# A change to a kernel

A Trainium2 kernel in Tile. Each change is traced through the code before it is run; then its result is given, and at the end why.

## The inputs

From the reference program:

~~~python
D_MODEL = 2048
BATCH = 1
SEQ = 512
DEPTH = 1
D_MIX = D_MODEL
D_HGRN = D_MIX // 2
HGRN_HEAD = 128
HGRN_HEADS = D_HGRN // HGRN_HEAD
HGRN_CHUNK = 64
D_ATTN = D_MIX - D_HGRN
ATTN_HEAD = 64
ATTN_HEADS = D_ATTN // ATTN_HEAD
DILATED_PATTERNS = ((128, 1), (512, 4), (2048, 16))
NORM_EPS = 1e-6
SPLIT_WIDTHS = (D_HGRN, D_HGRN, D_HGRN, D_HGRN, D_ATTN, D_ATTN, D_ATTN, D_ATTN)
D_IN = sum(SPLIT_WIDTHS)
_first_inputs = first_inputs
_narrow_inputs = first_inputs
D_MIX_2 = D_MODEL
D_SGU = D_MIX_2 // 2
D_NA = D_MIX_2 - D_SGU
SGU_CHUNK = 128
SGU_GROUP = 128
SGU_GROUPS = D_SGU // SGU_GROUP
NA_HEAD_DIM = 64
NA_HEADS = D_NA // NA_HEAD_DIM
GRID_W = 64
NA_KH_MAX = 8
NA_KW = 16
NA_QC = 16
NA_KC = NA_QC + NA_KW
IN_SPLITS = (D_SGU, 2 * D_SGU, 3 * D_SGU, 3 * D_SGU + D_NA, 3 * D_SGU + 2 * D_NA, 3 * D_SGU + 3 * D_NA)
D_IN_2 = 3 * D_SGU + 4 * D_NA
DEEPNORM_ALPHA = (2 * DEPTH) ** 0.25
DEEPNORM_BETA = (8 * DEPTH) ** -0.25
ADA_SCALE = 0.1
LN_EPS = 1e-5
def setup_inputs(seed=0):
    out = dict(first_inputs(seed))
    for name, value in second_inputs(seed + 1).items():
        if name != "x":
            out[name + "_2"] = value
    for name, value in third_inputs(seed + 2).items():
        if name != "x":
            out[name + "_3"] = value
    return out
def setup_inputs(seed=0):
    import zlib
    import numpy as np
    out = dict(_drawn_inputs(seed))
    spreads = {}
    factors = {'gdn_norm_gain_3': 3.31}
    for name, (base, spread) in spreads.items():
        noise = np.random.default_rng([zlib.crc32(name.encode()), seed]).standard_normal(out[name].shape)
        drawn = base * np.exp(spread * noise) if base else spread * noise
        out[name] = __import__('jax').numpy.asarray(drawn.astype(out[name].dtype))
    for name, factor in factors.items():
        out[name] = (out[name] * factor).astype(out[name].dtype)
    return out
~~~

## The kernel

This version passes the check below. Parts that the changes do not touch are left out, as marked.

~~~python
import math
from collections import deque
from contextlib import ExitStack
import numpy as np
import concourse.bass as bass
import concourse.tile as tile
from concourse import mybir
F32 = mybir.dt.float32
F32R = mybir.dt.float32r
U32 = mybir.dt.uint32
I32 = mybir.dt.int32
AF = mybir.ActivationFunctionType
OP = mybir.AluOpType
AX = mybir.AxisListType.X
P = 128
T = 512
D = 2048
KT = D // P
BIG = 1.0e30
EPS = 1e-6
LN_EPS = 1e-5
NW = 5
SLOTS = {"y": 20, "e": 7, "w": 9}
WIDTH1, WIDTH2, WIDTH3 = 2, 2, 6
INV_STEPS = 16
FIRST1 = (8, 16, 0, 24)
FIRST2 = (8, 0, 16, 9)
FIRST3 = (50, 51, 52, 53)
GATES = 8
ALPHA = 2.0 ** 0.25
class Kernel:
    def __init__(self, ctx, tc, A, outs, stop=99):
        self.tc, self.nc, self.A, self.O, self.stop = tc, tc.nc, A, outs, stop
        nc = self.nc
        self.cp = ctx.enter_context(tc.tile_pool(name="cp", bufs=1))
        self.ap = ctx.enter_context(tc.tile_pool(name="ap", bufs=32))
        self.wp = ctx.enter_context(tc.tile_pool(name="wp", bufs=3))
        self.tp = ctx.enter_context(tc.tile_pool(name="tp", bufs=4))
        self.sp = ctx.enter_context(tc.tile_pool(name="sp", bufs=4))
        self.pm = ctx.enter_context(tc.tile_pool(name="pm", bufs=4, space=bass.MemoryType.PSUM))
        self.px = ctx.enter_context(tc.tile_pool(name="px", bufs=4, space=bass.MemoryType.PSUM))
        self.dp = ctx.enter_context(tc.tile_pool(name="dp", bufs=1, space=bass.MemoryType.DRAM))
        self.gp = ctx.enter_context(tc.tile_pool(name="gp", bufs=1))
        self.kp = ctx.enter_context(tc.tile_pool(name="kp", bufs=1))
        self.n = 0
        self.bgq = []
        C = self.A["const"]
        self.cst = self.cp.tile([P, C.shape[1]], F32, name="cst")
        nc.scalar.dma_start(self.cst, C)
        off = CONST_OFF
        self.ident = self.cst[:, off["ident"]:off["ident"] + P]
        self.mask_h = self.cst[:, off["mask_h"]:off["mask_h"] + P].bitcast(U32)
        self.par = self.cp.tile([P, self.A["par"].shape[1]], F32, name="par")
        nc.sync.dma_start(self.par, self.A["par"])
        self.ones = self.cp.tile([P, P], F32, name="ones")
        nc.vector.memset(self.ones, 1.0)
        self.nhalf = self.cp.tile([P, 32], F32, name="nhalf")
        nc.vector.memset(self.nhalf, -0.5)
        self.mask_na = self.cst[:, off["mask_na"]:off["mask_na"] + 96]
        self.mod2 = self.cp.tile([P, 48], F32, name="mod2")
        self.mod3 = self.cp.tile([P, 48], F32, name="mod3")
        self.triu = self.cst[:, off["triu"]:off["triu"] + P]
        self.later = self.cst[:, off["later"]:off["later"] + P]
        self.mask_c = self.cst[:, off["mask_c"]:off["mask_c"] + 2 * P]
        self.gld = self.dp.tile([2 * KT, P, T], F32, name="gld")
        self.reld = self.dp.tile([16, P, 384], F32, name="reld")
        self.res = self.dp.tile([KT, P, T], F32, name="res")
    def col(self, name, k=0, n=1):
        o = PAR_OFF[name] + k
        return self.par[:, o:o + n]
    def t(self, tag="w"):
        self.n += 1
        return self.tp.tile([P, T], F32, name=f"t{self.n}", tag=tag, bufs=SLOTS[tag])
    def y(self):
        return self.t("y")
    def e(self):
        return self.t("e")
    def a(self):
        self.n += 1
        return self.ap.tile([P, T], F32R, name=f"a{self.n}", tag="a")
    def k(self, tag):
        self.n += 1
        return self.kp.tile([P, T], F32, name=f"{tag}_{self.n}", tag=tag)
    def s(self, n=32):
        self.n += 1
        return self.sp.tile([P, 32], F32, name=f"s{self.n}", tag="s", bufs=24)[:, :n]
    def x(self):
        self.n += 1
        return self.px.tile([P, T], F32, name=f"x{self.n}", tag="x")
    def act(self, out, in_, fn=AF.Copy, **kw):
        return self.nc.scalar.activation(out, in_, fn, **kw)
    def tt(self, out, a, b, op=OP.mult):
        return self.nc.vector.tensor_tensor(out, a, b, op)
    def stt(self, out, a, s, b, op0=OP.mult, op1=OP.mult):
        return self.nc.vector.scalar_tensor_tensor(out, a, s, b, op0=op0, op1=op1)
    def ts(self, out, a, s1, s2=None, op0=OP.mult, op1=OP.add):
        if s2 is None:
            return self.nc.vector.tensor_scalar(out, a, s1, None, op0)
        return self.nc.vector.tensor_scalar(out, a, s1, s2, op0, op1)
    def mm(self, out, l, r, start=True, stop=True):
        return self.nc.tensor.matmul(out, l, r, start=start, stop=stop, skip_group_check=True)
    def tr4(self, src):
        b = self.x()
        for p in range(4):
            self.nc.tensor.transpose(b[:, p * P:(p + 1) * P], src[:, p * P:(p + 1) * P], self.ident)
        return b
    def rsqrt_cols(self, out, ss, scale, eps):
        n = out.shape[-1]
        u = self.s(n)
        self.ts(u, ss, scale, eps)
        self.nc.gpsimd.tensor_tensor(out, u, self.nhalf[:, :n], OP.pow)
    def bcast_cols(self, cols):
        dg = self.t()
        for j in range(4):
            self.ts(dg[:, j * P:(j + 1) * P], self.ident, cols[:, j:j + 1])
        b = self.x()
        self.mm(b, self.ones, dg)
        return b
    def wchunk(self, src, n=1024, bg=True, piece=512):
        nc = self.nc
        self.n += 1
        raw = self.wp.tile([P, 1024], F32, name=f"wr{self.n}", tag="wr", bufs=3)
        nc.sync.dma_start(raw[:, :n], src)
        out = []
        for o in range(0, n, piece):
            m = min(piece, n - o)
            hi = self.wp.tile([P, 512], F32R, name=f"wh{self.n}_{o}", tag="wh", bufs=NW)
            lo = self.wp.tile([P, 512], F32R, name=f"wl{self.n}_{o}", tag="wl", bufs=NW)
# ... lines 129 to 134 left out
    def unit_steps(self, w, ct, rhs):
        nk = len(rhs)
        self.n += 1
        ps = self.pm.tile([P, T], F32, name=f"pm{self.n}", tag="m")
# ... lines 139 to 150 left out
    def first_units(self, w, cts, make):
        rhs = []
        pss = []
        for _ in cts:
            self.n += 1
            pss.append(self.pm.tile([P, T], F32, name=f"pm{self.n}", tag="m"))
# ... lines 157 to 170 left out
    def unit(self, w, ct, rhs):
        steps = self.unit_steps(w, ct, rhs)
        while True:
            try:
                next(steps)
            except StopIteration as e:
                return e.value
    def drive(self, todo, width, fillers=(), done=None):
# ... lines 179 to 195 left out
        def start(q):
            g = q.popleft()
            active.append(g)
            advance(g)
        def step():
            for g in list(active):
                if g not in waiting:
                    advance(g)
        waiting = set()
        while todo or active or fillers:
# ... lines 206 to 214 left out
            if queue:
# ... lines 216 to 224 left out
                advance(g, ps)
    def split(self, src):
        hi, lo = self.a(), self.a()
        self.act(hi, src)
        self.tt(lo, src, hi.bitcast(F32), OP.subtract)
        return hi, lo
    def silu2(self, z, rows=None):
        th = self.e()
        if rows is not None:
            ps, z = z, self.e()
            self.tt(z, ps, rows)
        self.act(th, z, AF.Tanh, scale=0.5)
        self.stt(th, th, 1.0, z, OP.add, OP.mult)
        return th
    def block1(self):
# ... lines 240 to 260 left out
        self.rows1 = self.cp.tile([P, T], F32, name="rows1")
# ... lines 262 to 267 left out
        self.act(th, d, AF.Tanh, scale=0.5)
# ... lines 269 to 272 left out
        self.at = [self.k("acc2"), self.k("km")]
        for q in self.d1 + self.at:
            nc.gpsimd.memset(q, 0.0)
        ys = [None] * 16
# ... lines 277 to 282 left out
        self.drive(todo, WIDTH1, done=first)
        return ys
    def gate(self, ys, i, w, ct, h, rows=None):
        g = self.silu2((yield w, ct, h), rows)
        while ys[i] is None:
            yield
        self.tt(ys[i], ys[i], g)
    def hgrn(self, hd, h, w, ys):
        nc = self.nc
        d1, at = self.d1[hd % 2], self.at[hd % 2]
# ... lines 293 to 295 left out
        self.act(f, f, AF.Tanh, scale=0.5)
# ... lines 297 to 320 left out
        st = [None] * 8
# ... lines 322 to 334 left out
        pq = yield w, hd, h
        qd = self.silu2(pq, self.rows1)
        self.tt(qd, qd, e)
        yield
        pa = self.x()
        for p in range(4):
            c = slice(p * P, (p + 1) * P)
            self.mm(pa[:, c], kd[:, c], qd[:, c])
        nc.vector.copy_predicated(at.rearrange("p (n t) -> p n t", t=P),
                                  self.mask_h[:, None, :].to_broadcast([P, 4, P]),
                                  pa.rearrange("p (n t) -> p n t", t=P))
        yield
        po = self.x()
        for p in range(4):
            c = slice(p * P, (p + 1) * P)
            self.mm(po[:, c], at[:, c], it[:, c], start=True, stop=False)
            for r in range(2):
                cc = 2 * p + r
                if cc:
                    self.mm(po[64 * r:64 * r + 64, c], qd[:, 64 * cc:64 * cc + 64], st[cc], start=False, stop=r == 1)
        on = self.t()
        self.act(on, po, AF.Square)
        ss = self.s(4)
        nc.vector.tensor_reduce(ss, on.rearrange("p (n t) -> p n t", t=P), AX, OP.add)
        rc = self.s(4)
        self.rsqrt_cols(rc, ss, 1.0 / P, 4.0 * EPS)
        self.tt(on.rearrange("p (n t) -> p n t", t=P), po.rearrange("p (n t) -> p n t", t=P),
                rc[:, :, None].to_broadcast([P, 4, P]))
        pg = yield w, 24 + hd, h
        g = self.silu2(pg, self.rows1)
        ot = self.tr4(on)
        yo = self.y()
        self.act(yo, ot, scale=self.lbc[:, 16:17])
        self.tt(yo, yo, g)
        ys[hd] = yo
    def softmax_block(self, sc, n, bias, den, s_out):
        nm = self.s(1)
        self.nc.vector.tensor_tensor_reduce(s_out, sc, bias, 1.0, 3.0e38, OP.add, OP.min, accum_out=nm)
        self.act(s_out, s_out, AF.Exp, bias=nm, scale=-1.0, accum_out=den)
    def pipeline(self, n, *stages):
        for i in range(n + len(stages) - 1):
            for s in reversed(range(len(stages))):
                if 0 <= i - s < n:
                    stages[s](i - s)
            yield
    def dilated(self, p, h, w, ys):
        nc = self.nc
        pq = yield w, 32 + p, h
        q = self.e()
        self.stt(q, pq, -0.125, self.rows1)
        pk = yield w, 40 + p, h
        k = self.e()
        self.tt(k, pk, self.rows1)
        pv = yield w, 48 + p, h
        v = self.e()
        self.tt(v, pv, self.rows1)
        bts = [self.t(), self.t()]
        for hh in range(2):
            nc.sync.dma_start(bts[hh], self.A["dilb"][2 * p + hh])
        yield
        vt = self.t()
        self.act(vt, self.tr4(v))
        den = self.s(8)
        po = self.x()
        prs, pts = {}, {}
        def scores(i):
            qi, hh = i // 2, i % 2
            r, n = slice(64 * hh, 64 * hh + 64), P * (qi + 1)
            sc = self.x()
            self.mm(sc[:, :n], q[r, qi * P:(qi + 1) * P], k[r, :n])
            prs[i] = self.t()
            self.softmax_block(sc[:, :n], n, bts[hh][:, T - n:], den[:, i:i + 1], prs[i][:, :n])
        def turn(i):
            pts[i] = self.turn(prs.pop(i), i // 2 + 1)
        def out(i):
            qi, hh = i // 2, i % 2
            r = slice(64 * hh, 64 * hh + 64)
            self.pv(pts.pop(i), vt, po[:, i * 64:i * 64 + 64], [(j, r) for j in range(qi + 1)])
        yield from self.pipeline(8, scores, turn, out)
        ys[8 + p] = yield from self.finish_pair(po, den)
    def turn(self, pr, nb):
        b = self.x()
        for j in range(nb):
            self.nc.tensor.transpose(b[:, j * P:(j + 1) * P], pr[:, j * P:(j + 1) * P], self.ident)
        pt = self.t()
        self.act(pt[:, :nb * P], b[:, :nb * P])
        return pt
    def pv(self, pt, vt, out, vs):
        for j, (blk, c) in enumerate(vs):
            self.mm(out, pt[:, j * P:(j + 1) * P], vt[:, blk * P + c.start:blk * P + c.stop],
                    start=j == 0, stop=j == len(vs) - 1)
    def finish_pair(self, po, den):
        rd = self.s(8)
        self.nc.vector.reciprocal(rd, den)
        on = self.t()
        self.tt(on.rearrange("p (n d) -> p n d", d=64), po.rearrange("p (n d) -> p n d", d=64),
                rd[:, :, None].to_broadcast([P, 8, 64]))
        yield
        ot = self.tr4(on)
        yo = self.y()
        self.act(yo, ot, scale=0.5)
        return yo
    def bg(self):
        if self.bgq:
            try:
                next(self.bgq[0])
            except StopIteration:
                self.bgq.pop(0)
                self.bg()
    def drain_bg(self):
        while self.bgq:
            self.bg()
    def mods(self, wada, c, b, mod):
        nc = self.nc
        sc = self.cp.tile([P, KT], F32, name=f"sc_{c}")
        self.act(sc, self.col(c, 0, KT), AF.Tanh, scale=0.5)
        self.stt(sc, sc, 1.0, self.col(c, 0, KT), OP.add, OP.mult)
        self.ts(sc, sc, 0.5)
        for sl in range(6):
            self.n += 1
            acc = self.gp.tile([P, 1024], F32, name=f"ga{self.n}", tag="ga", bufs=1)
            for k in range(KT):
                raw = self.gp.tile([P, 1024], F32, name=f"gr{self.n}_{k}", tag="gr", bufs=2)
                nc.sync.dma_start(raw, wada[sl, k])
                if k == 0:
                    self.ts(acc, raw, sc[:, 0:1])
                else:
                    self.stt(acc, raw, sc[:, k:k + 1], acc, OP.mult, OP.add)
                yield
            ps = self.x()
# ... lines 465 to 468 left out
    def stat_begin(self, n):
        self.acc = [self.k(f"acc{i}") for i in range(n)]
    def stat_add(self, i, k, src):
        if k == 0:
            self.nc.gpsimd.tensor_copy(self.acc[i], src)
        elif k < KT - 1:
            self.nc.gpsimd.tensor_tensor(self.acc[i], self.acc[i], src, OP.add)
    def stat_end(self, lasts):
        ps = self.x()
        for i, a in enumerate(self.acc):
            for j in range(4):
                self.mm(ps[:, 4 * i + j:4 * i + j + 1], a[:, j * P:(j + 1) * P], self.ones[:, 0:1],
                        start=i == 0 and j == 0, stop=False)
        for i, a in enumerate(lasts):
            for j in range(4):
                self.mm(ps[:, 4 * i + j:4 * i + j + 1], a[:, j * P:(j + 1) * P], self.ones[:, 0:1],
                        start=False, stop=True)
        return ps
    def feature_mean(self, out, src):
        b = self.x()
        self.mm(b, self.ones, src)
        self.act(out, b, scale=1.0 / P)
    def out1(self, ys):
        nc = self.nc
        ysp = [self.split(v) for v in ys]
        self.stat_begin(3)
        ds = []
        for ct in range(KT):
            ps = self.unit(self.A["wo1"], ct, ysp)
            xr = self.t()
            nc.sync.dma_start(xr, self.A["xt"][ct])
            self.tt(xr, ps, xr, OP.add)
            if ct == 0:
                u0 = self.t()
                self.ts(u0, xr, self.col("final_gain", 0))
                km = self.km = self.k("km")
                self.feature_mean(km, u0)
            d = self.y()
            self.stt(d, xr, self.col("final_gain", ct), km, OP.mult, OP.subtract)
            ds.append(d)
            sq = self.t()
            self.act(sq, d, AF.Square)
            self.act(xr, xr, AF.Square)
            nc.sync.dma_start(self.res[ct], d)
            for i, v in enumerate((d, sq, xr)):
                self.stat_add(i, ct, v)
        self.sc2 = self.cp.tile([P, 32], F32, name="sc2")
        self.ts(self.sc2, self.mod2[:, 16:48], 1.0, None, OP.add)
        ps = self.stat_end([d, sq, xr])
# ... lines 518 to 521 left out
        self.tt(c, m, m)
        self.tt(v, v, c, OP.subtract)
        nc.gpsimd.tensor_tensor(g, v, self.nhalf[:, :4], OP.pow)
        self.stt(c, m, -1.0, g, OP.mult, OP.mult)
        gb, cb = self.bcast_cols(g), self.bcast_cols(c)
        mod = self.mod2
        def make(k):
            t1 = self.t()
            self.tt(t1, ds[k], gb)
            self.tt(t1, t1, cb, OP.add)
            self.act(t1, t1, AF.Identity, scale=self.sc2[:, k:k + 1], bias=mod[:, k:k + 1])
            return self.split(t1)
        h, first = self.first_units(self.A["w2"], FIRST2, make)
        r = self.s(4)
        self.ts(a, ps[:, 8:12], 1.0 / D, EPS)
        nc.gpsimd.tensor_tensor(r, a, self.nhalf[:, :4], OP.pow)
        self.ts(r, r, ALPHA)
        self.rb = self.k("acc0")
        self.act(self.rb, self.bcast_cols(r))
        return h, first
    def sgu(self, g, h, w, ys):
        nc = self.nc
        ld = self.t()
        A = self.A
        nc.sync.dma_start(ld[:, 0:P], A["wsT"][g])
        for i, nm in ((1, "sgu_b"), (2, "b_sp")):
            src = A[nm]
            nc.sync.dma_start(ld[:, i * P:(i + 1) * P],
                              bass.AP(tensor=src.tensor, offset=src.offset + g * P, ap=[[0, P], [1, P]]))
        wst = ld[:, 0:P]
        pv = yield w, 8 + g, h
        gv = self.e()
        self.act(gv, pv, AF.Gelu)
        yield
        bank = self.tr4(gv)
        st, mv, rs = self.s(24), self.s(8), self.s(4)
        for n in range(4):
            nc.vector.bn_stats(st[:, 6 * n:6 * n + 6], bank[:, n * P:(n + 1) * P])
            nc.vector.bn_aggr(mv[:, 2 * n:2 * n + 2], st[:, 6 * n:6 * n + 6])
        self.rsqrt_cols(rs, mv[:, 1::2], 1.0, LN_EPS)
        vn = self.t()
        for n in range(4):
            c = slice(n * P, (n + 1) * P)
            self.ts(vn[:, c], bank[:, c], mv[:, 2 * n:2 * n + 1], rs[:, n:n + 1], OP.subtract, OP.mult)
        pu = yield w, g, h
        gu = self.e()
        self.act(gu, pu, AF.Gelu)
        yield
        yield
        tb = self.x()
        self.mm(tb[:, 0:P], ld[:, P:2 * P], wst)
        tg = ld[:, 3 * P:4 * P]
        self.tt(tg, tb[:, 0:P], ld[:, 2 * P:3 * P], OP.add)
        b2 = self.x()
        for n in range(4):
            c = slice(n * P, (n + 1) * P)
            self.mm(b2[:, c], vn[:, c], wst)
        y = self.y()
        self.stt(y.rearrange("p (n t) -> p n t", t=P), b2.rearrange("p (n t) -> p n t", t=P),
                 self.col("sgu_g", g), tg[:, None, :].to_broadcast([P, 4, P]), OP.mult, OP.add)
        self.tt(y, y, gu)
        pz = yield w, 16 + g, h
        z = self.silu2(pz)
        self.stt(y, y, 0.5, z)
        ys[g] = y
    def na(self, p, h, w, ys):
        nc = self.nc
        pq = yield w, 24 + p, h
        q = self.e()
        grid = lambda a: a.rearrange("p (r b c) -> p b r c", r=8, c=16)
        blk = lambda a: a.rearrange("p (b r c) -> p b r c", r=8, c=16)
        shifted = lambda a: a.rearrange("p (r x) -> p r x", r=8)[:, :, 8:56].rearrange("p r (b c) -> p b r c", c=16)
        for b in range(4):
            self.act(blk(q)[:, b], grid(pq)[:, b], scale=-0.125)
        nbs = []
        for hh in range(2):
            st, nb, nb2 = self.t(), self.t(), self.t()
            nc.sync.dma_start(st[:, 0:384], self.A["rpb"][2 * p + hh])
            sv = st[:, 0:384].rearrange("p (a b) -> p a b", a=8)
            nbs.append([nb[:, 0:256], nb[:, 256:512], nb[:, 256:512], nb2[:, 0:256]])
            for v, dst in ((0, nb[:, 0:256]), (1, nb[:, 256:512]), (2, nb2[:, 0:256])):
                off = (16, 8, 0)[v]
                nc.gpsimd.tensor_tensor(
                    dst.rearrange("p (a r c) -> p a r c", a=2, r=8),
                    self.mask_na[:, v * 32:v * 32 + 32].rearrange("p (a c) -> p a c", a=2)[:, :, None, :]
                        .to_broadcast([P, 2, 8, 16]),
                    sv[:, :, off:off + 32].rearrange("p r (a c) -> p a r c", a=2), OP.subtract)
        ks, vts = [], []
        for ct, dst in ((32, ks), (40, vts)):
            src = yield w, ct + p, h
            e, o = self.e(), self.e()
            for b in range(4):
                self.act(blk(e)[:, b], grid(src)[:, b])
            for b in range(3):
                self.act(blk(o)[:, b], shifted(src)[:, b])
            dst += [e, o]
        yield
        vts = [self.turn(v, nb) for v, nb in zip(vts, (4, 3))]
        den = self.s(8)
        po = self.x()
        where = [(0, 0), (1, 0), (1, 1), (0, 2)]
        prs, pts = {}, {}
        def scores(j):
            hh, half = j // 2, j % 2
            r = slice(64 * hh, 64 * hh + 64)
            sc, pr = self.x(), self.t()
            for i in range(2):
                cb = 2 * half + i
                kt, o = where[cb]
                self.mm(sc[:, 256 * i:256 * i + 256], q[r, cb * P:(cb + 1) * P], ks[kt][r, o * P:o * P + 256])
            for i in range(2):
                cb = 2 * half + i
                self.softmax_block(sc[:, 256 * i:256 * i + 256], 256, nbs[hh][cb],
                                   den[:, 2 * cb + hh:2 * cb + hh + 1], pr[:, 256 * i:256 * i + 256])
            prs[j] = pr
        def turn(j):
            pts[j] = self.turn(prs.pop(j), 4)
        def out(j):
            hh, half = j // 2, j % 2
            r = slice(64 * hh, 64 * hh + 64)
            pt = pts.pop(j)
            for i in range(2):
                cb = 2 * half + i
                kt, o = where[cb]
                self.pv(pt[:, 256 * i:256 * i + 256], vts[kt], po[:, cb * P + 64 * hh:cb * P + 64 * hh + 64],
                        [(o, r), (o + 1, r)])
        yield from self.pipeline(4, scores, turn, out)
        rd = self.s(8)
        nc.vector.reciprocal(rd, den)
        on = self.t()
        self.tt(on.rearrange("p (n d) -> p n d", d=64), po.rearrange("p (n d) -> p n d", d=64),
                rd[:, :, None].to_broadcast([P, 8, 64]))
        yield
        ot = self.tr4(on)
        y = self.y()
        for b in range(4):
            self.act(grid(y)[:, b], blk(ot)[:, b], scale=0.5)
        ys[8 + p] = y
    def block2(self, h, first):
        w = self.A["w2"]
        ys = [None] * 16
        todo = [self.sgu(g, h, w, ys) for g in range(8)]
        for p in range(8):
            todo.append(self.na(p, h, w, ys))
            if p:
                todo.append(self.gate(ys, 7 + p, w, 47 + p, h))
        todo.append(self.gate(ys, 15, w, 55, h))
        self.drive(todo, WIDTH2, done=first)
        return ys
    def out2(self, ys):
        nc = self.nc
        ysp = [self.split(v) for v in ys]
        G, B = self.col("ln_g", 0, KT), self.col("ln_b", 0, KT)
        cf = self.cp.tile([P, 3, KT], F32, name="cf2")
# ... lines 676 to 680 left out
        for i, v in enumerate((cf[:, 1], cf[:, 2], bb)):
            nc.vector.tensor_reduce(sm[:, i:i + 1], v, AX, OP.add)
        kp = self.x()
        self.mm(kp[:, 0:3], self.ones, sm)
        nc.vector.tensor_copy(K, kp[:, 0:3])
        sc3 = self.cp.tile([P, KT], F32, name="sc3")
        self.gc3 = self.cp.tile([P, 8], F32, name="gc3")
        mod = self.mod3
        acc = [self.e(), self.e(), self.e(), self.k("acc1"), self.k("acc2")]
        km = self.e()
        ds = []
        for ct in range(KT):
            ps = self.unit(self.A["wo2"], ct, ysp)
            xr = self.t()
            nc.sync.dma_start(xr, self.res[ct])
            self.tt(xr, xr, self.km, OP.add)
            self.tt(xr, xr, self.rb)
            self.stt(xr, ps, self.sc2[:, 16 + ct:17 + ct], xr, OP.mult, OP.add)
            if ct == 0:
                self.feature_mean(km, xr)
            d = self.y()
            self.tt(d, xr, km, OP.subtract)
# ... lines 703 to 716 left out
        st = self.x()
# ... lines 718 to 731 left out
        S = [s20[:, i::5] for i in range(5)]
        m, v, q, p, al, be = (self.s(4) for _ in range(6))
# ... lines 734 to 754 left out
        def make(k):
            t1 = self.t()
            self.tt(t1, ds[k], alb)
            self.tt(t1, t1, beb, OP.add)
            self.act(t1, t1, AF.Identity, scale=gsc[:, k:k + 1], bias=mod[:, k:k + 1])
            self.stt(t1, pb, bsc[:, k:k + 1], t1, OP.mult, OP.add)
            return self.split(t1)
        h, first = self.first_units(self.A["w3"], FIRST3, make)
        return h, first
    def small_products(self, h):
        nc = self.nc
        pss = []
        for n in range(4):
            self.n += 1
            pss.append(self.pm.tile([P, T], F32, name=f"pm{self.n}", tag="m"))
        W = 272
        for k0 in range(0, KT, 3):
# ... lines 772 to 779 left out
        self.vb = [self.cp.tile([P, T], F32, name=f"vb{i}") for i in range(2)]
        ba = self.cp.tile([P, 64], F32, name="ba")
# ... lines 782 to 786 left out
    def exp_cols(self, out, x):
        n = x.shape[-1]
        C = lambda nm, dt=F32: self.cp.tile([P, n], dt, name=nm)
# ... lines 790 to 801 left out
    def log1p_cols(self, out, x):
        n = x.shape[-1]
        C = lambda nm: self.cp.tile([P, n], F32, name=nm)
        s, s2, p = C("lp_s"), C("lp_2"), C("lp_p")
        self.ts(s, x, 2.0, None, OP.add)
        self.nc.vector.reciprocal(s, s)
        self.tt(s, s, x)
        self.tt(s2, s, s)
        self.ts(p, s2, 2.0 / 17)
        for k in range(15, 1, -2):
            self.stt(p, p, 2.0 / k, s2, OP.add, OP.mult)
        self.stt(out, p, 2.0, s, OP.add, OP.mult)
    def gdn_scalars(self, ba):
        nc = self.nc
        v = ba.rearrange("p (n c) -> p n c", c=16)
        C = lambda nm: self.cp.tile([P, 32], F32, name=nm)
# ... lines 818 to 822 left out
        x40, e40 = self.cp.tile([P, 40], F32, name="x40"), self.cp.tile([P, 40], F32, name="e40")
# ... lines 824 to 832 left out
        ps = self.x()
# ... lines 834 to 843 left out
    def conv(self, ps, i):
        w = lambda j: self.col("conv", 4 * i + j)
        a = self.e()
        self.act(a, ps, scale=w(3))
        for s in (1, 2, 3):
            self.stt(a[:, s:], ps[:, :T - s], w(3 - s), a[:, s:], OP.mult, OP.add)
        th = self.t()
        self.act(th, a, AF.Tanh, scale=0.5)
        self.stt(a, th, 1.0, a, OP.add, OP.mult)
        return a
    def sumsq_cols(self, sq):
        ps = self.x()
        for n in range(4):
            self.mm(ps[:, n:n + 1], sq[:, n * P:(n + 1) * P], self.ones[:, 0:1])
        r = self.s(4)
        self.rsqrt_cols(r, ps[:, 0:4], 1.0, 4.0 * EPS)
        return r
    def square(self, src):
        sq = self.t()
        self.act(sq, src, AF.Square)
        return sq
    def hc(self, cols, hd):
        return cols[:, hd::8]
    def rows(self, out, a, cols):
        self.tt(out.rearrange("p (n d) -> p n d", d=P), a.rearrange("p (n d) -> p n d", d=P),
                cols[:, :, None].to_broadcast([P, 4, P]))
    def gdn_k(self, hd, h, w, ks, free):
        nc = self.nc
        while not free():
# ... lines 873 to 878 left out
        kt = self.tr4(k)
# ... lines 880 to 891 left out
        kf, kbf = self.y(), self.t()
# ... lines 893 to 907 left out
        at = self.y()
        self.tt(at, gm, dec)
        ks[hd] = kf, kd, dec, at
    def inverse_blocks(self, ats, f0s):
        nc = self.nc
        self.n += 1
        B = 16 * len(ats)
        fs = self.gp.tile([P, 1024], F32, name=f"fs{self.n}", tag="gr", bufs=2)
        pr = self.gp.tile([P, 1024], F32, name=f"fp{self.n}", tag="gr", bufs=2)
        tm = self.gp.tile([P, 1024], F32, name=f"ft{self.n}", tag="ga", bufs=1)
        du = self.dp.tile([B, 1024], F32, name=f"du{self.n}")
        dt = self.dp.tile([B, 1024], F32, name=f"dt{self.n}")
# ... lines 920 to 935 left out
        for a in range(len(ats)):
            for b in range(4):
                p0 = 16 * a + 4 * b
                nc.sync.dma_start(
                    f0s[a][32 * b:32 * b + 32, :].rearrange("j (n i) -> j n i", i=P)[:, :, 32 * b:32 * b + 32],
                    dt[p0:p0 + 4].rearrange("n (j i) -> j n i", i=32))
    def inverse_join(self, at, f0):
        nc = self.nc
        m = lambda i: self.mask_c[:, None, i * P:(i + 1) * P].to_broadcast([P, 4, P])
# ... lines 945 to 972 left out
        return e
    def gdn_qv(self, hd, h, w, ks, qs):
        while ks[hd] is None:
            yield
        kf, kd, dec, at = ks[hd]
# ... lines 978 to 992 left out
    def gdn_scan(self, hd, kf, kd, e, q, rq, at, vb):
        nc = self.nc
        sl = [slice(n * P, (n + 1) * P) for n in range(4)]
        pq, pav, w1 = self.x(), self.x(), self.t()
        st = None
        for n in range(4):
# ... lines 999 to 1010 left out
            if n < 3:
                self.mm(ch[:, 2 * P:3 * P], kd[:, c], vn)
                self.n += 1
                s2 = self.sp.tile([P, P], F32, name=f"S{self.n}", tag="S", bufs=3)
# ... lines 1015 to 1038 left out
        self.act(y, self.tr4(o), scale=self.gdng)
        return y
    def gdn(self, h, w, ys):
        nc = self.nc
        ks, qs, f0s, inv = [None] * 8, [None] * 8, [None] * 8, [False] * 8
        names = ("acc0", "acc1", "acc2", "km")
        def inverse(g):
            heads = (2 * g, 2 * g + 1)
            while any(ks[a] is None for a in heads):
                yield
            for a in heads:
                f0s[a] = self.k(names[a % 4])
                nc.gpsimd.memset(f0s[a], 0.0)
            self.inverse_blocks([ks[a][3] for a in heads], f0s[2 * g:2 * g + 2])
            for _ in range(INV_STEPS):
                yield
            for a in heads:
                inv[a] = True
        def scan(a):
            while not inv[a] or qs[a] is None or (a and ys[a - 1] is None):
                yield
            kf, kd, dec, at = ks[a]
            q, rq, vb = qs[a]
            e = yield from self.inverse_join(at, f0s[a])
            yield
            ys[a] = yield from self.gdn_scan(a, kf, kd, e, q, rq, dec, vb)
        todo = []
        for g in range(4):
            key = [self.gdn_k(a, h, w, ks, lambda a=a: a < 4 or ys[a - 4] is not None) for a in (2 * g, 2 * g + 1)]
            todo += key + [inverse(g)]
            if g:
                for a in (2 * g - 2, 2 * g - 1):
                    todo += [self.gdn_qv(a, h, w, ks, qs), scan(a)]
        for a in (6, 7):
            todo += [self.gdn_qv(a, h, w, ks, qs), scan(a)]
        return todo
    def head_norm(self, ps, scale, o):
        a = self.e()
        self.act(a, ps)
        yield
        tb = self.tr4(a)
        v = lambda b: b.rearrange("p (n d) -> p n d", d=64)
        self.act(a, tb, AF.Square)
        ss, r = self.s(8), self.s(8)
        self.nc.vector.tensor_reduce(ss, v(a), AX, OP.add)
        self.rsqrt_cols(r, ss, 1.0 / 64, EPS)
        self.tt(v(a), v(tb), r[:, :, None].to_broadcast([P, 8, 64]))
        yield
        yield
        self.act(o, self.tr4(a), scale=scale)
    def rel_bias(self):
        nc = self.nc
        ld, rb = self.t(), self.s(16)
        nc.sync.dma_start(ld[0:32, 0:384], self.A["rel1h"])
        nc.sync.dma_start(rb[0:32], self.A["rel"])
        mk = self.t()
        nc.sync.dma_start(mk[0:16, 0:384], self.A["relmask"])
        ps = self.x()
        self.mm(ps[0:16, 0:384], rb[0:32], ld[0:32, 0:384])
        self.tt(mk[0:16, 0:384], ps[0:16, 0:384], mk[0:16, 0:384], OP.add)
        nc.sync.dma_start(self.reld, mk[0:16, None, 0:384].to_broadcast([16, P, 384]))
    def swa_k(self, i, h, w, kf, scale):
        ps = yield w, 40 + i, h
        o = self.y()
        yield from self.head_norm(ps, scale, o)
        kf[i] = o
    def swa(self, i, h, w, kf, ys):
        nc = self.nc
        kv = i // 4
        ps = yield w, 32 + i, h
        nbs = [self.t(), self.t()]
        for hh in range(2):
            hd = SWA_ORDER[2 * i + hh]
            src = self.reld
            nc.sync.dma_start(nbs[hh][:, 0:256], bass.AP(tensor=src.tensor, offset=src.offset + hd * P * 384 + 127,
                                                         ap=[[383, P], [1, 256]]))
        q = self.t()
        yield from self.head_norm(ps, -1.0, q)
        while kf[kv] is None:
            yield
        yield
        k, vt = kf[kv], self.vb[kv]
        nm, den = self.s(8), self.s(8)
        po = self.x()
        prs, pts = {}, {}
        def blocks(half):
            return [(0, 0, 0, P), (1, 0, P, 2 * P)] if half == 0 else [(2, 1, 0, 2 * P), (3, 2, 2 * P, 2 * P)]
        def scores(j):
            hh, half = j // 2, j % 2
            r = slice(64 * hh, 64 * hh + 64)
            hd = SWA_ORDER[2 * i + hh]
            sc, pr = self.x(), self.t()
            for qi, k0, c, n in blocks(half):
                self.mm(sc[:, c:c + n], q[r, qi * P:(qi + 1) * P], k[r, k0 * P:k0 * P + n])
            for qi, k0, c, n in blocks(half):
                m = nm[:, 2 * qi + hh:2 * qi + hh + 1]
                nc.vector.tensor_tensor_reduce(pr[:, c:c + n], sc[:, c:c + n], nbs[hh][:, 256 - n:256], 1.0,
                                               self.nsink[:, hd:hd + 1], OP.add, OP.min, accum_out=m)
                self.act(pr[:, c:c + n], pr[:, c:c + n], AF.Exp, bias=m, scale=-1.0,
                         accum_out=den[:, 2 * qi + hh:2 * qi + hh + 1])
            prs[j] = pr
        def turn(j):
            pts[j] = self.turn(prs.pop(j), 3 + j % 2)
        def out(j):
            hh, half = j // 2, j % 2
            r = slice(64 * hh, 64 * hh + 64)
            pt = pts.pop(j)
            for qi, k0, c, n in blocks(half):
                self.pv(pt[:, c:c + n], vt, po[:, qi * P + 64 * hh:qi * P + 64 * hh + 64],
                        [(k0 + b, r) for b in range(n // P)])
        yield from self.pipeline(4, scores, turn, out)
        es = self.s(8)
        for hh in range(2):
            hd = SWA_ORDER[2 * i + hh]
            self.act(es[:, hh::2], nm[:, hh::2], AF.Exp, bias=self.rowp[:, 16 + hd:17 + hd])
        self.tt(den, den, es, OP.add)
        ys[8 + i] = yield from self.finish_pair(po, den)
    def block3(self, h, first):
        nc = self.nc
        w = self.A["w3"]
        self.rowp = self.cp.tile([P, 32], F32, name="rowp")
        src = self.A["rows3"]
        nc.sync.dma_start(self.rowp, bass.AP(tensor=src.tensor, offset=src.offset, ap=[[0, P], [1, 32]]))
        self.nsink = self.cp.tile([P, 16], F32, name="nsink")
        self.ts(self.nsink, self.rowp[:, 16:32], -1.0)
        cc = self.cp.tile([P, 2], F32, name="cc")
# ... lines 1165 to 1168 left out
        for ct, ps in first.items():
# ... lines 1170 to 1172 left out
        for ct in range(len(first), len(first) + 2):
            self.gl_out(ct, self.unit(w, 50 + ct, h))
        ys, kf = [None] * 16, [None, None]
        todo = self.gdn(h, w, ys)
        todo += [self.swa_k(i, h, w, kf, cc[:, 1:2]) for i in range(2)]
# ... lines 1178 to 1184 left out
    def gl(self, ct, h, w):
        self.gl_out(ct, (yield w, 50 + ct, h))
    def gl_out(self, ct, ps):
        g = self.e()
        self.act(g, ps, AF.Tanh, scale=0.5)
        self.nc.sync.dma_start(self.gld[ct], g)
    def out3(self, ys):
# ... lines 1192 to 1194 left out
        for ct in range(KT):
# ... lines 1196 to 1205 left out
        gate = self.cp.tile([P, KT], F32, name="gate3")
        self.ts(gate, self.mod3[:, 32:48], 0.5)
        gb, cb = self.k("acc0"), self.k("acc1")
        self.act(gb, self.bcast_cols(self.gc3[:, 0:4]))
        self.act(cb, self.bcast_cols(self.gc3[:, 4:8]))
        for ct in range(KT):
# ... lines 1212 to 1219 left out
    def run(self):
        self.bgq.append(self.mods(self.A["wada2"], "c2", "b2", self.mod2))
        self.bgq.append(self.mods(self.A["wada3"], "c3", "b3", self.mod3))
        h, first = self.out1(self.block1())
        h, first = self.out2(self.block2(h, first))
        self.out3(self.block3(h, first))
def _dilated_negbias():
    j = np.arange(T)
    dl = np.arange(P)[:, None] + 384 - j[None, :]
    n = ((dl >= 0) & (dl <= 128)).astype(np.float64) + ((dl >= 0) & (dl % 4 == 0)) + ((dl >= 0) & (dl % 16 == 0))
    out = np.empty((16, P, T), np.float32)
    for h in range(16):
        slope = 2.0 ** (-8.0 * (h + 1) / 16)
        with np.errstate(divide="ignore"):
            out[h] = np.where(n > 0, slope * dl - np.log(np.maximum(n, 1)), BIG)
    return out
def _consts():
    parts, off, o = [], {}, 0
    def add(name, a):
        nonlocal o
        off[name] = o
        o += a.shape[1]
        parts.append(a.astype(np.float32))
# ... lines 1243 to 1257 left out
def _cols(a):
    return np.ascontiguousarray(a.reshape(-1, P).T)
def _wtile(w, perm=None):
    K, N = w.shape
    return np.ascontiguousarray(
        w.reshape(K // 1024, 8, P, N // P, P).transpose(3, 0, 2, 1, 4).reshape(N // P, K // 1024, P, 1024))
def _rpb_rows(r):
    p = np.pad(r, ((0, 0), (0, 0), (16, 16)))
    q = [p[:, 7 - i:15 - i, 15 - c:63 - c] for i in range(8) for c in range(16)]
    return np.ascontiguousarray(np.stack(q, 1).reshape(16, P, 384))
def _adatile(w):
    return np.ascontiguousarray(w.reshape(KT, P, 6, 1024).transpose(2, 0, 1, 3))
SWA_ORDER = [0, 4, 1, 5, 2, 6, 3, 7, 8, 12, 9, 13, 10, 14, 11, 15]
PAR_LAYOUT = [("norm_gain", 16), ("lb_logits", 16), ("hgrn_gnorm", 1), ("final_gain", 16),
              ("c2", 16), ("b2", 48), ("sgu_g", 8), ("ln_g", 16), ("ln_b", 16), ("c3", 16), ("b3", 48),
              ("norm_gain3", 16), ("conv", 96), ("gdn_gain", 1), ("qk_gain", 2)]
PAR_OFF = {}
# ... lines 1275 to 1278 left out
_, CONST_OFF = _consts()
def prepare(i):
    a = {k: np.asarray(v) for k, v in i.items()}
    A = {}
    A["const"] = _consts()[0]
    A["xt"] = np.ascontiguousarray(a["x"][0].T.reshape(KT, P, T))
    par = {
# ... lines 1286 to 1294 left out
        "qk_gain": np.stack([np.tile(a["q_norm_gain_3"][0], 2), np.tile(a["k_norm_gain_3"][0], 2)], 1),
# ... lines 1296 to 1320 left out
def _rel_tables():
    dist = 255 - np.arange(384)
    ok = (dist >= 0) & (dist < 128)
    d = np.maximum(dist, 1).astype(np.float32)
    large = 16 + (np.log(d / np.float32(16)) / np.float32(math.log(128 / 16)) * np.float32(16)).astype(np.int32)
    bucket = np.where(dist < 16, np.maximum(dist, 0), np.minimum(large, 31))
    hot = np.zeros((32, 384), np.float32)
    hot[bucket[ok], np.arange(384)[ok]] = -1.0
    return hot, np.ascontiguousarray(np.broadcast_to(np.where(ok, 0.0, BIG).astype(np.float32), (16, 384)))
def kernel(**inputs):
    import concourse.bacc as bacc
    from concourse.bass_utils import run_bass_kernel_spmd
    A = prepare(inputs)
    nc = bacc.Bacc("TRN2", target_bir_lowering=False, num_devices=1)
    arrays = {f"in_{k}_dram": v for k, v in A.items()}
    aps = {k: nc.dram_tensor(f"in_{k}_dram", v.shape, mybir.dt.from_np(v.dtype), kind="ExternalInput").ap()
           for k, v in A.items()}
    out = nc.dram_tensor("out_0_dram", (KT, P, T), F32, kind="ExternalOutput").ap()
# ... lines 1339 to 1344 left out
~~~

## The check

Each version is built for the chip and then run in the instruction-level simulator with its race detector on. The run must end, and the outputs must be finite and agree with the reference within bounds. A version can fail by a data race, a semaphore race, a deadlock, NaN or inf, wrong values, a read of memory that it has not written, or a refusal by the build. The simulator fills memory that was never written with NaN and refuses most reads of bytes that still belong to an earlier tile. Tile gives a tile its slot at its first write; tiles of one tag take their slots in the order in which the code first writes them, while other ready work may be reordered; a deadlock over slots is found when the kernel is built. The race detector takes semaphore waits and drains, with what follows from them, as order. Queue order serves between TensorE's matmuls and transposes, except in the row-tile case below; on another engine it does not order a compute instruction's write after an earlier compute instruction's read, whatever the distance. It also counts as data races, when nothing orders them, two engines on one PSUM bank and 32-partition quadrant, reads included; two matmuls from different row tiles of one tiling mode into one bank and quadrant; and two Pool instructions in which different Q7 cores both read or both write the same 16 partitions, the cores being counted from each operand's start partition. A wait on an engine's compute instruction covers its earlier compute instructions. Most reads of SBUF or PSUM bytes last written under another tensor's name are refused, padding included.

## Change 1, to the kernel above

~~~diff
--- before.py
+++ after.py
@@ -21,7 +21,7 @@
 LN_EPS = 1e-5
 NW = 5
 SLOTS = {"y": 20, "e": 7, "w": 9}
-WIDTH1, WIDTH2, WIDTH3 = 2, 2, 6
+WIDTH1, WIDTH2, WIDTH3 = 2, 2, 5
 INV_STEPS = 16
 FIRST1 = (8, 16, 0, 24)
 FIRST2 = (8, 0, 16, 9)
@@ -43,6 +43,7 @@
         self.gp = ctx.enter_context(tc.tile_pool(name="gp", bufs=1))
         self.kp = ctx.enter_context(tc.tile_pool(name="kp", bufs=1))
         self.n = 0
+        self.nk = -1
         self.bgq = []
         C = self.A["const"]
         self.cst = self.cp.tile([P, C.shape[1]], F32, name="cst")
@@ -68,19 +69,19 @@
     def col(self, name, k=0, n=1):
         o = PAR_OFF[name] + k
         return self.par[:, o:o + n]
-    def t(self, tag="w"):
+    def t(self, tag="w", dt=F32):
         self.n += 1
-        return self.tp.tile([P, T], F32, name=f"t{self.n}", tag=tag, bufs=SLOTS[tag])
-    def y(self):
-        return self.t("y")
-    def e(self):
-        return self.t("e")
+        return self.tp.tile([P, T], dt, name=f"t{self.n}", tag=tag, bufs=SLOTS[tag])
+    def y(self, dt=F32):
+        return self.t("y", dt)
+    def e(self, dt=F32):
+        return self.t("e", dt)
     def a(self):
         self.n += 1
         return self.ap.tile([P, T], F32R, name=f"a{self.n}", tag="a")
-    def k(self, tag):
+    def k(self, tag, dt=F32):
         self.n += 1
-        return self.kp.tile([P, T], F32, name=f"{tag}_{self.n}", tag=tag)
+        return self.kp.tile([P, T], dt, name=f"{tag}_{self.n}", tag=tag)
     def s(self, n=32):
         self.n += 1
         return self.sp.tile([P, 32], F32, name=f"s{self.n}", tag="s", bufs=24)[:, :n]
@@ -377,14 +378,39 @@
                 if 0 <= i - s < n:
                     stages[s](i - s)
             yield
+    def stack_q(self, z):
+        out = []
+        for hh in range(2):
+            r, o = slice(64 * hh, 64 * hh + 64), slice(64 - 64 * hh, 128 - 64 * hh)
+            q = self.e(F32R)
+            self.act(q[r], z[r])
+            self.tt(q[o], z[r], q[r].bitcast(F32), OP.subtract)
+            out.append(q)
+        return out
+    def stack_k(self, z, new):
+        out = []
+        for hh in range(2):
+            r, o = slice(64 * hh, 64 * hh + 64), slice(64 - 64 * hh, 128 - 64 * hh)
+            hi, lo = new(), new()
+            self.act(hi[r], z[r])
+            self.act(hi[o], z[r])
+            self.tt(lo[r], z[r], hi[r].bitcast(F32), OP.subtract)
+            self.tt(lo[o], z[r], hi[r].bitcast(F32), OP.subtract)
+            out.append((hi, lo))
+        return out
+    def knew(self):
+        self.nk += 1
+        return self.k(("acc0", "acc1", "acc2", "km")[self.nk % 4], F32R)
     def dilated(self, p, h, w, ys):
         nc = self.nc
         pq = yield w, 32 + p, h
-        q = self.e()
-        self.stt(q, pq, -0.125, self.rows1)
+        z = self.e()
+        self.stt(z, pq, -0.125, self.rows1)
+        q = self.stack_q(z)
         pk = yield w, 40 + p, h
-        k = self.e()
-        self.tt(k, pk, self.rows1)
+        z = self.e()
+        self.tt(z, pk, self.rows1)
+        k = self.stack_k(z, self.knew)
         pv = yield w, 48 + p, h
         v = self.e()
         self.tt(v, pv, self.rows1)
@@ -399,9 +425,9 @@
         prs, pts = {}, {}
         def scores(i):
             qi, hh = i // 2, i % 2
-            r, n = slice(64 * hh, 64 * hh + 64), P * (qi + 1)
+            n = P * (qi + 1)
             sc = self.x()
-            self.mm(sc[:, :n], q[r, qi * P:(qi + 1) * P], k[r, :n])
+            self.scores(sc[:, :n], q[hh][:, qi * P:(qi + 1) * P], [v[:, :n] for v in k[hh]])
             prs[i] = self.t()
             self.softmax_block(sc[:, :n], n, bts[hh][:, T - n:], den[:, i:i + 1], prs[i][:, :n])
         def turn(i):
@@ -412,6 +438,9 @@
             self.pv(pts.pop(i), vt, po[:, i * 64:i * 64 + 64], [(j, r) for j in range(qi + 1)])
         yield from self.pipeline(8, scores, turn, out)
         ys[8 + p] = yield from self.finish_pair(po, den)
+    def scores(self, out, q, ks):
+        self.mm(out, q, ks[0], stop=False)
+        self.mm(out, q, ks[1], start=False)
     def turn(self, pr, nb):
         b = self.x()
         for j in range(nb):
@@ -501,7 +530,7 @@
             if ct == 0:
                 u0 = self.t()
                 self.ts(u0, xr, self.col("final_gain", 0))
-                km = self.km = self.k("km")
+                km = self.km = self.y()
                 self.feature_mean(km, u0)
             d = self.y()
             self.stt(d, xr, self.col("final_gain", ct), km, OP.mult, OP.subtract)
@@ -536,7 +565,7 @@
         self.ts(a, ps[:, 8:12], 1.0 / D, EPS)
         nc.gpsimd.tensor_tensor(r, a, self.nhalf[:, :4], OP.pow)
         self.ts(r, r, ALPHA)
-        self.rb = self.k("acc0")
+        self.rb = self.y()
         self.act(self.rb, self.bcast_cols(r))
         return h, first
     def sgu(self, g, h, w, ys):
@@ -587,48 +616,44 @@
     def na(self, p, h, w, ys):
         nc = self.nc
         pq = yield w, 24 + p, h
-        q = self.e()
-        grid = lambda a: a.rearrange("p (r b c) -> p b r c", r=8, c=16)
-        blk = lambda a: a.rearrange("p (b r c) -> p b r c", r=8, c=16)
-        shifted = lambda a: a.rearrange("p (r x) -> p r x", r=8)[:, :, 8:56].rearrange("p r (b c) -> p b r c", c=16)
+        at = lambda a, c, n: a.rearrange("p (r c) -> p r c", r=8)[:, :, c:c + n]
+        rows = lambda a: a.rearrange("p (r c) -> p r c", r=8)
+        window = (0, 8, 24, 32)
+        z = self.e()
         for b in range(4):
-            self.act(blk(q)[:, b], grid(pq)[:, b], scale=-0.125)
-        nbs = []
+            self.act(rows(z[:, b * P:(b + 1) * P]), at(pq, 16 * b, 16), scale=-0.125)
+        q = self.stack_q(z)
+        pk = yield w, 32 + p, h
+        k = self.stack_k(pk, self.knew)
+        pv = yield w, 40 + p, h
+        vs = [self.e(), self.e()]
+        for cb in range(4):
+            self.act(rows(vs[cb // 2][:, cb % 2 * 256:cb % 2 * 256 + 256]), at(pv, window[cb], 32))
+        while p and ys[7 + p] is None:
+            yield
+        nbs, last = [], self.t()
         for hh in range(2):
-            st, nb, nb2 = self.t(), self.t(), self.t()
+            nb, st = self.t(), self.t()
             nc.sync.dma_start(st[:, 0:384], self.A["rpb"][2 * p + hh])
             sv = st[:, 0:384].rearrange("p (a b) -> p a b", a=8)
-            nbs.append([nb[:, 0:256], nb[:, 256:512], nb[:, 256:512], nb2[:, 0:256]])
-            for v, dst in ((0, nb[:, 0:256]), (1, nb[:, 256:512]), (2, nb2[:, 0:256])):
+            nbs.append([nb[:, 0:256], nb[:, 256:512], nb[:, 256:512], last[:, 256 * hh:256 * hh + 256]])
+            for v, cb in ((0, 0), (1, 1), (2, 3)):
                 off = (16, 8, 0)[v]
-                nc.gpsimd.tensor_tensor(
-                    dst.rearrange("p (a r c) -> p a r c", a=2, r=8),
-                    self.mask_na[:, v * 32:v * 32 + 32].rearrange("p (a c) -> p a c", a=2)[:, :, None, :]
-                        .to_broadcast([P, 2, 8, 16]),
-                    sv[:, :, off:off + 32].rearrange("p r (a c) -> p a r c", a=2), OP.subtract)
-        ks, vts = [], []
-        for ct, dst in ((32, ks), (40, vts)):
-            src = yield w, ct + p, h
-            e, o = self.e(), self.e()
-            for b in range(4):
-                self.act(blk(e)[:, b], grid(src)[:, b])
-            for b in range(3):
-                self.act(blk(o)[:, b], shifted(src)[:, b])
-            dst += [e, o]
-        yield
-        vts = [self.turn(v, nb) for v, nb in zip(vts, (4, 3))]
+                nc.gpsimd.tensor_tensor(rows(nbs[hh][cb]),
+                                        self.mask_na[:, None, v * 32:v * 32 + 32].to_broadcast([P, 8, 32]),
+                                        sv[:, :, off:off + 32], OP.subtract)
+        yield
+        vts = [self.turn(v, 4) for v in vs]
         den = self.s(8)
         po = self.x()
-        where = [(0, 0), (1, 0), (1, 1), (0, 2)]
         prs, pts = {}, {}
         def scores(j):
             hh, half = j // 2, j % 2
-            r = slice(64 * hh, 64 * hh + 64)
             sc, pr = self.x(), self.t()
             for i in range(2):
                 cb = 2 * half + i
-                kt, o = where[cb]
-                self.mm(sc[:, 256 * i:256 * i + 256], q[r, cb * P:(cb + 1) * P], ks[kt][r, o * P:o * P + 256])
+                self.scores(sc[:, 256 * i:256 * i + 256], q[hh][:, cb * P:(cb + 1) * P],
+                            [at(a, window[cb], 32) for a in k[hh]])
             for i in range(2):
                 cb = 2 * half + i
                 self.softmax_block(sc[:, 256 * i:256 * i + 256], 256, nbs[hh][cb],
@@ -642,9 +667,8 @@
             pt = pts.pop(j)
             for i in range(2):
                 cb = 2 * half + i
-                kt, o = where[cb]
-                self.pv(pt[:, 256 * i:256 * i + 256], vts[kt], po[:, cb * P + 64 * hh:cb * P + 64 * hh + 64],
-                        [(o, r), (o + 1, r)])
+                self.pv(pt[:, 256 * i:256 * i + 256], vts[half], po[:, cb * P + 64 * hh:cb * P + 64 * hh + 64],
+                        [(2 * i, r), (2 * i + 1, r)])
         yield from self.pipeline(4, scores, turn, out)
         rd = self.s(8)
         nc.vector.reciprocal(rd, den)
@@ -655,7 +679,7 @@
         ot = self.tr4(on)
         y = self.y()
         for b in range(4):
-            self.act(grid(y)[:, b], blk(ot)[:, b], scale=0.5)
+            self.act(at(y, 16 * b, 16), rows(ot[:, b * P:(b + 1) * P]), scale=0.5)
         ys[8 + p] = y
     def block2(self, h, first):
         w = self.A["w2"]
@@ -1099,21 +1123,23 @@
         nc.sync.dma_start(self.reld, mk[0:16, None, 0:384].to_broadcast([16, P, 384]))
     def swa_k(self, i, h, w, kf, scale):
         ps = yield w, 40 + i, h
-        o = self.y()
-        yield from self.head_norm(ps, scale, o)
-        kf[i] = o
+        z = self.e()
+        yield from self.head_norm(ps, scale, z)
+        kf[i] = self.stack_k(z, self.knew if i else lambda: self.y(F32R))
     def swa(self, i, h, w, kf, ys):
         nc = self.nc
         kv = i // 4
         ps = yield w, 32 + i, h
-        nbs = [self.t(), self.t()]
+        nb = self.t()
+        nbs = [nb[:, 0:256], nb[:, 256:512]]
         for hh in range(2):
             hd = SWA_ORDER[2 * i + hh]
             src = self.reld
-            nc.sync.dma_start(nbs[hh][:, 0:256], bass.AP(tensor=src.tensor, offset=src.offset + hd * P * 384 + 127,
+            nc.sync.dma_start(nbs[hh], bass.AP(tensor=src.tensor, offset=src.offset + hd * P * 384 + 127,
                                                          ap=[[383, P], [1, 256]]))
-        q = self.t()
-        yield from self.head_norm(ps, -1.0, q)
+        z = self.e()
+        yield from self.head_norm(ps, -1.0, z)
+        q = self.stack_q(z)
         while kf[kv] is None:
             yield
         yield
@@ -1125,11 +1151,10 @@
             return [(0, 0, 0, P), (1, 0, P, 2 * P)] if half == 0 else [(2, 1, 0, 2 * P), (3, 2, 2 * P, 2 * P)]
         def scores(j):
             hh, half = j // 2, j % 2
-            r = slice(64 * hh, 64 * hh + 64)
             hd = SWA_ORDER[2 * i + hh]
             sc, pr = self.x(), self.t()
             for qi, k0, c, n in blocks(half):
-                self.mm(sc[:, c:c + n], q[r, qi * P:(qi + 1) * P], k[r, k0 * P:k0 * P + n])
+                self.scores(sc[:, c:c + n], q[hh][:, qi * P:(qi + 1) * P], [a[:, k0 * P:k0 * P + n] for a in k[hh]])
             for qi, k0, c, n in blocks(half):
                 m = nm[:, 2 * qi + hh:2 * qi + hh + 1]
                 nc.vector.tensor_tensor_reduce(pr[:, c:c + n], sc[:, c:c + n], nbs[hh][:, 256 - n:256], 1.0,
~~~

### Trace

1. The diff, hunk by hunk.
- `WIDTH3` 6→5; `self.nk = -1` added; `t/y/e/k` take a dtype, byte size unchanged.
- New `stack_q` (two "e" F32R tiles), `stack_k` (four tiles), and `knew`, cycling tags acc0, acc1, acc2, km.
- `dilated`: stacked q and k; local `scores` calls the new method `self.scores`, two matmuls into one "x" range.
- `out1`: `self.km` and `self.rb` move from kp tags to "y".
- `na`: strided windows replace even/odd copies; keys in kp; a guard on `ys[7 + p]`; bias order (r c); V windows in two "e" tiles.
- `swa_k`: keys in four "y" tiles (i=0) or kp tags (i=1). `swa`: both biases in one "w" tile, q in "e".

2. Arithmetic of the stack. For hh=0, r=0:64 and o=64:128; for hh=1 they swap. `self.act(q[r], z[r])` and `self.tt(q[o], z[r], ...)` give q = [hi; lo]. `stack_k` puts hi in both halves of one tile and lo in both halves of the other. The 128-row contraction gives qhi·khi+qlo·khi, and the second matmul adds qhi·klo+qlo·klo. The total is (qhi+qlo)(khi+klo). Every half is written before the matmul, so nothing unwritten is contracted.

3. Legality. `tt(q[o], z[r], q[r].bitcast(F32))` has both inputs starting at the same partition; only the output starts elsewhere. The Trainium skill's rule on two SBUF inputs in different quadrants concerns inputs, so it is not met. In `na`, `stack_k(pk, ...)` has one PSUM input and one SBUF input, within the limit of one PSUM tensor input. ScalarE and VectorE both read the pk bank; that would collide if unordered, but Tile serializes same-bank access by two engines within a tensor. F32R outputs from act and subtract already appear in `split`.

4. PSUM groups. `self.scores` opens with start and ends with `start=False`. In `na` the bank holds columns 0:256, then 256:512. The second start clears bits over the whole bank, as the Trainium skill's PSUM page says, but the first group has received both its matmuls by then, and data is not cleared. The `swa` ranges also close one at a time. No partial sum is lost.

5. Does the `na` window order agree everywhere? The old `where` gave column starts 0, 8, 24, 32 for cb 0..3, which equals `window`. Keys are now (r, c32). Bias `rows(nbs[hh][cb])` takes `sv[:, :, off:off+32]`, also (r, c32), and `mask_na` runs over the same 32 columns. For cb=0 bias v=0, cb=1 and 2 share v=1, cb=3 uses `last`. V: cb=0 fills `vs[0][:,0:256]`, cb=3 fills `vs[1][:,256:512]`; `pv` uses `vts[half]`, blocks 2i and 2i+1. For j=1, i=1, cb=3 that is blocks 2, 3 of `vts[1]`, correct. Output goes back through `at(y, 16 * b, 16)`, with query order b, r, c as in z. The moving operand is [P, 8, 32] against an output of [P, 256]: 256 elements both, element steps within the partition, 32 contiguous. That the builder accepts unlike ranks is not shown in a printed line, and stays a small residue.

6. kp slots in block 2. Each tag has one slot, and each `stack_k` takes all four, so nk stays aligned. na 1's keys wait for na 0's last scores. Could na 0's scores wait on na 1? The "x" tiles of na 1, those of `turn` and `scores` among them, all come after `while p and ys[7 + p] is None`. For p=1 that is ys[8], set by na 0 at its end. All na 0 "x" tiles therefore precede na 1's. Meanwhile pk of na 1 holds one of four "m" banks, and na 0's scores need none. The guard closes the cycle.

7. "e" slots there, seven. Held: q of na 0 (2), q of na 1 (2), vs of na 0 (2), vs of na 1 (2) makes eight; the eighth waits for na 0's vs, freed by its `turn`, which needs only x and w tiles that come before na 1's. It is a wait, not a cycle.

8. `dilated` has no such guard. d0 and d1 may be active together under width 2. If d1's scores(0) were traced before d0's scores(6), d1's "x" tile would stand ahead of d0's while its keys wait on d0: a deadlock. d0 needs about ten advances after its pv; d1 still has its own pv unit to run. How many advances a unit allows lies in `drive` and `unit_steps`, partly left out, as is the todo list of `block1`. The "e" count is q 2 + q 2 + z 1 + v 2 = 7, which fits. Nothing printed shows the bad interleave; the spacing favours d0 finishing first. The same holds for hgrn 7's `at` tiles against d0's keys.

9. "y" slots, twenty. out1: 16 ds + km + rb = 18, and old ys go after `split`. Block 2: 16 ys + 2 = 18, with ds released after `make`. out2 reads `self.km` and `self.rb` in its loop beside new ds: 18 again. In block 3 kf[0] takes four rather than two in all; with ys and the gdn pairs (at most four heads) about 17, inside 20, is only a rough estimate. The full count includes lines left out.

10. kf[1] in kp against `f0s`. `inverse(3)` stands before `swa_k` in todo, and its memsets come as soon as ks[6] and ks[7] exist; `gdn_qv` 7 needs ks[7] too, so kf[1] is written after f0s[7]. It waits for `inverse_join` of scan 7, whose code precedes swa 4 by several units. `swa` holds two "e" tiles per pair where it held a "w" before; five at once would exceed seven, yet units come singly and a pair needs about a dozen advances, with the width cut to 5. Here too `drive` decides and is not fully visible.

11. swa bias: `nb` holds both halves, each filled by its own DMA before `nbs[hh][:, 256 - n:256]` is read. Names: the local `scores` and method `self.scores` do not clash, and the comprehension's `v` is its own.

12. Weighing. No wrong value, race, unwritten read or illegal operand was found. The remaining risk is a slot cycle in `dilated` or `swa`, resting on unseen pacing. The riskiest new access is `stack_k` into single-slot kp tags; in block 2 `while p and ys[7 + p] is None` closes it. The forecast is a pass, with deadlock as the likeliest alternative.

Verdict before the run: it passes the check (chance of passing: 66 in 100).

### Result

The version passed the check.

## Why change 1 passed

A near version deadlocked:

~~~text
DeadlockException: Deadlock detected!
Tile a1873_14758 (needed by I-14760, InstActivation from kernel.py::92) is waiting for a slot of tag 'a' of pool 'ap' (bufs=32); all of that tag's slots are held by a1139_8830, a1140_8831, a1146_8862, a1147_8863, a1149_8870, a1150_8871, a1152_8878, a1153_8879, a1159_8958, a1160_8959, a1162_8966, a1163_8967, a1165_8974, a1166_8975, a1168_8982, a1169_8983, a1175_9062, a1176_9063, a1178_9070, a1179_9071, a1181_9078, a1182_9079, a1184_9086, a1185_9087, a1191_9166, a1192_9167, a1194_9174, a1195_9175, a1197_9182, a1198_9183, a1200_9190, a1201_9191.
[cut]
~~~

From that version to this one (the hunks that bear on the fault; 2 others are left out):

~~~diff
--- before.py
+++ after.py
@@ -531,5 +531,5 @@
                 u0 = self.t()
                 self.ts(u0, xr, self.col("final_gain", 0))
-                km = self.km = self.k("km")
+                km = self.km = self.y()
                 self.feature_mean(km, u0)
             d = self.y()
@@ -566,5 +566,5 @@
         nc.gpsimd.tensor_tensor(r, a, self.nhalf[:, :4], OP.pow)
         self.ts(r, r, ALPHA)
-        self.rb = self.k("acc0")
+        self.rb = self.y()
         self.act(self.rb, self.bcast_cols(r))
         return h, first
@@ -624,15 +624,4 @@
             self.act(rows(z[:, b * P:(b + 1) * P]), at(pq, 16 * b, 16), scale=-0.125)
         q = self.stack_q(z)
-        nbs = []
-        for hh in range(2):
-            st, nb, nb2 = self.t(), self.t(), self.t()
-            nc.sync.dma_start(st[:, 0:384], self.A["rpb"][2 * p + hh])
-            sv = st[:, 0:384].rearrange("p (a b) -> p a b", a=8)
-            nbs.append([nb[:, 0:256], nb[:, 256:512], nb[:, 256:512], nb2[:, 0:256]])
-            for v, dst in ((0, nb[:, 0:256]), (1, nb[:, 256:512]), (2, nb2[:, 0:256])):
-                off = (16, 8, 0)[v]
-                nc.gpsimd.tensor_tensor(dst.rearrange("p (r c) -> p r c", r=8),
-                                        self.mask_na[:, None, v * 32:v * 32 + 32].to_broadcast([P, 8, 32]),
-                                        sv[:, :, off:off + 32], OP.subtract)
         pk = yield w, 32 + p, h
         k = self.stack_k(pk, self.knew)
~~~

Four kp tags, acc0, acc1, acc2 and km, have one slot each, and `knew` now cycles keys through them in `na`. The easiest break was a tile of block 2's surroundings still sitting there. `self.km` and `self.rb` are written in `out1` and read in `out2`: `self.tt(xr, xr, self.km, OP.add)` and `self.tt(xr, xr, self.rb)`.

The near version kept them as `self.k("km")` and `self.k("acc0")`. The first key of `na` 0 would then wait for acc0, released only by `out2`, which needs `ys[8]` from that same `na`. By the stated rule that tiles of one tag are first written in code order, no reordering escapes this. Now `self.y()` holds both: 16 + 2 = 18 of 20 slots.

The message fits but does not name the pair. a1873_14758 waits for tag 'a', and the 32 holders, in pairs, look like block 2's 16 `split` pairs of `h`; likely `out2`'s splits waiting on a stuck block 2.

A second pressure on slots went too, but it is not shown to be a fault: the kernel before change 1 also took its biases early, with two `vts` a pair, and passed. Early biases of two `na` pairs hold 4 + 4 of nine "w" slots, and two `vts` make ten. The guard `while p and ys[7 + p] is None` now comes before the biases. Whether that alone deadlocks: not run.

On a chip. No chip run of this version is shown, and a pass in the simulator leaves that open.

The trace in hindsight. Step 6 looked in the right place, the single slot per tag, but only at `na` 1 against `na` 0, where the guard keeps `na` 1's "x" tiles behind `na` 0's; it did not ask about older tiles in those slots. The reasons are incomplete, though: step 9 only counts `self.km` and `self.rb` in "y", 18 of 20, and does not ask what they would have blocked in acc0 and km; step 12 credits the guard alone. The pass settles the doubts left open in steps 5, 8, 9 and 10 for this build: the moving operand's rank was accepted, and no slot cycle arose in `dilated` or `swa`. Steps 8, 9 and 10 rested on left-out lines of `drive`, `unit_steps`, `block1` and the gdn methods; "about 17" in step 9 was an estimate.

To carry over. When a change sends new tiles through single-slot tags, list every older tile under those tags whose last read comes after the new tiles' use and needs its result, directly or through other work, and check that it has moved elsewhere or no longer needs that result.
